# A change to a kernel

A Trainium2 kernel in Tile. Each change is traced through the code before it is run; then its result is given, and at the end why.

## The inputs

From the reference program:

~~~python
D_MODEL = 1024
BATCH = 1
SEQ = 2048
DEPTH = 1
DEC_BATCH = 8
DEC_SEQ = 1
PAST_LEN = 512
PAGE_SIZE = 128
D_MIX = D_MODEL
D_ATT = D_MIX // 2
D_CHK = D_MIX - D_ATT
HEAD_DIM = 64
N_HEADS = D_ATT // HEAD_DIM
CHUNK = 128
CH_GROUP = 128
N_GROUPS = D_CHK // CH_GROUP
Q_BLOCK = 128
EPS = 1e-6
SCALE = HEAD_DIM ** -0.5
SPLIT_IDX = (D_ATT, 2 * D_ATT, 3 * D_ATT, 3 * D_ATT + N_HEADS, 4 * D_ATT + N_HEADS,
             4 * D_ATT + N_HEADS + D_CHK, 4 * D_ATT + N_HEADS + 2 * D_CHK)
D_IN = 4 * D_ATT + N_HEADS + 3 * D_CHK
kernel_name = 'hymba_fox_chunk_gmlp_decode_step'
_drawn_inputs = setup_inputs
def setup_inputs(seed: int = 0) -> dict:
    key = jax.random.key(seed)
    ks = jax.random.split(key, 16)
    f32 = jnp.float32
    n_pages = PAST_LEN // PAGE_SIZE
    n_used = DEC_BATCH * n_pages
    n_phys = n_used + (n_used + 3) // 4
    nrm = jax.random.normal
    x_prompt = nrm(ks[0], (BATCH, SEQ, D_MODEL), f32)
    x_sample = nrm(ks[1], (DEC_BATCH, DEC_SEQ, D_MODEL), f32)
    cache_k = nrm(ks[2], (DEPTH, n_phys, PAGE_SIZE, N_HEADS, HEAD_DIM), f32)
    cache_v = nrm(ks[3], (DEPTH, n_phys, PAGE_SIZE, N_HEADS, HEAD_DIM), f32)
    cache_logf = jax.nn.log_sigmoid(3.0 + nrm(ks[4], (DEPTH, n_phys, PAGE_SIZE, N_HEADS), f32))
    page_table = jax.random.permutation(ks[5], n_phys)[:n_used].reshape(DEC_BATCH, n_pages).astype(jnp.int32)
    g_norm = 1.0 + 0.02 * nrm(ks[6], (DEPTH, D_MODEL), f32)
    w_in = nrm(ks[7], (DEPTH, D_MODEL, D_IN), f32) * D_MODEL ** -0.5
    b_f = 3.0 + 0.5 * nrm(ks[8], (DEPTH, N_HEADS), f32)
    g_q = 1.0 + 0.02 * nrm(ks[9], (DEPTH, HEAD_DIM), f32)
    g_k = 1.0 + 0.02 * nrm(ks[10], (DEPTH, HEAD_DIM), f32)
    g_v = 1.0 + 0.02 * nrm(ks[11], (DEPTH, D_CHK), f32)
    w_s = nrm(ks[12], (DEPTH, N_GROUPS, CHUNK, CHUNK), f32) * CHUNK ** -0.5
    b_s = 1.0 + 0.1 * nrm(ks[13], (DEPTH, N_GROUPS, CHUNK), f32)
    w_out = nrm(ks[14], (DEPTH, D_MIX, D_MODEL), f32) * D_MIX ** -0.5
    return {'x_prompt': x_prompt, 'x_sample': x_sample, 'cache_k': cache_k, 'cache_v': cache_v,
            'cache_logf': cache_logf, 'page_table': page_table, 'g_norm': g_norm, 'w_in': w_in,
            'b_f': b_f, 'g_q': g_q, 'g_k': g_k, 'g_v': g_v, 'w_s': w_s, 'b_s': b_s, 'w_out': w_out}
def setup_inputs(seed=0):
    import zlib
    import numpy as np
    out = dict(_drawn_inputs(seed))
    spreads = {}
    factors = {'cache_logf': 3.08, 'g_norm': 2.721, 'g_q': 25.047, 'g_v': 7.463}
    for name, (base, spread) in spreads.items():
        noise = np.random.default_rng([zlib.crc32(name.encode()), seed]).standard_normal(out[name].shape)
        drawn = base * np.exp(spread * noise) if base else spread * noise
        out[name] = __import__('jax').numpy.asarray(drawn.astype(out[name].dtype))
    for name, factor in factors.items():
        out[name] = (out[name] * factor).astype(out[name].dtype)
    return out
~~~

## The kernel

This version passes the check below. Parts that the changes do not touch are left out, as marked.

~~~python
from contextlib import ExitStack
import concourse.bass as bass
import concourse.tile as tile
from concourse import bass_utils, mybir
from concourse.masks import make_identity
from concourse._compat import with_exitstack
F32 = mybir.dt.float32
F32R = mybir.dt.float32r
BF16 = mybir.dt.bfloat16
I32 = mybir.dt.int32
AF = mybir.ActivationFunctionType
ALU = mybir.AluOpType
AX = mybir.AxisListType
PSUM = bass.MemoryType.PSUM
DRAM = bass.MemoryType.DRAM
P = 128
SEQ = 2048
D = 1024
KT = D // P
NT = SEQ // P
NH = 8
HD = 64
NG = 4
EPS = 1e-6
SCALE = HD ** -0.5
BIG = 1e30
DB = 8
NPG = 4
D_IN = 3592
OQ, OK, OV, OF = 0, 512, 1024, 1536
OZA, OU, OGV, OZC = 1544, 2056, 2568, 3080
NCP = 2
FILL = 0.38
LAG = 4600.0
AVLAG = 3
NPAIR = 5
WK = 10
FGAP = 1800.0
NSC = 2
NTP = 3
NAV = 2
KB0 = (0, 4, 12, 24)
QCS = (0, 1, 2, 3)
POOLSUM = (0, 1, 2, 3)
AHEAD = 0.6
QLEAD = 4
PRE = 1.2
DEC = (3300, 10000, 5000, 18000)
DSTART = 3
OAHEAD = 2
KORDER = (4, 5, 6, 7, 0, 1, 2, 3)
WOENG = ('act',)
OFIRST = 2
PAIRS = (14,)
TLAG = 1300.0
TLAG0 = 1300.0
ACLAG = 4000.0
@with_exitstack
def hymba_step(ctx, tc, x_prompt, x_sample, cache_k, cache_v, cache_logf, page_table, g_norm, w_in,
               b_f, g_q, g_k, g_v, w_s, b_s, w_out,
               y_prompt, y_sample, k_prompt, v_prompt, logf_prompt,
               k_sample, v_sample, logf_sample, gv_sample):
    nc = tc.nc
    n_phys = cache_k.shape[1]
    x = x_prompt[0]
    xs = x_sample.rearrange("b s d -> (b s) d")
    w = w_in[0]
    wo = w_out[0]
    y = y_prompt[0]
    ys = y_sample.rearrange("b s d -> (b s) d")
    k_out = k_prompt[0, 0].rearrange("s h d -> s (h d)")
    v_out = v_prompt[0, 0].rearrange("s h d -> s (h d)")
    lf_out = logf_prompt[0, 0]
    ks_out = k_sample[0].rearrange("b s h d -> (b s) (h d)")
    vs_out = v_sample[0].rearrange("b s h d -> (b s) (h d)")
    lfs_out = logf_sample[0].rearrange("b s h -> (b s) h")
    gvs_out = gv_sample[0].rearrange("b s g c -> (b s) (g c)")
    ck = cache_k[0].rearrange("n p h d -> n p (h d)")
    cv = cache_v[0].rearrange("n p h d -> n p (h d)")
    clf = cache_logf[0]
    const = ctx.enter_context(tc.tile_pool(name="const", bufs=1))
    big = ctx.enter_context(tc.tile_pool(name="big", bufs=16))
    med = ctx.enter_context(tc.tile_pool(name="med", bufs=11))
    wk = ctx.enter_context(tc.tile_pool(name="wk", bufs=WK))
    sm = ctx.enter_context(tc.tile_pool(name="sm", bufs=12))
    dr = ctx.enter_context(tc.tile_pool(name="dr", bufs=1, space=DRAM))
    cnt = [0]
    def tname(t):
        cnt[0] += 1
        return f"{t}_{cnt[0]}"
    def s8(dt=F32, t="s8"):
        return big.tile([P, 2048], dt, tag="s8", name=tname(t))
    def s4(dt=F32, t="s4"):
        return med.tile([P, D], dt, tag="s4", name=tname(t))
    def raw2():
        return med.tile([P, 512], F32, tag="raw", bufs=3, name=tname("raw"))
    def s2(dt=F32, t="s2"):
        return wk.tile([P, 512], dt, tag="t2", name=tname(t))
    def small(n):
        return sm.tile([P, 8], F32, tag="sm", name=tname("sm"))[:, :n]
    pool_of = {}
    def bank(tag, n=512):
        pool, bufs = pool_of[tag]
        return pool.tile([P, n], F32, tag=tag, bufs=bufs, name=tname(tag))
    class Pe:
        clock = 0.0
        waiting = []
        given = 0
        decode, steps = 1e12, None
    def pe(ns):
        Pe.clock += ns
    def later(ns, fn):
        Pe.given += 1
        Pe.waiting.append((Pe.clock + ns, Pe.given, fn))
        Pe.waiting.sort(key=lambda w_: w_[:2])
    def pump(all_=False):
        while Pe.waiting and (all_ or Pe.waiting[0][0] <= Pe.clock):
            Pe.waiting.pop(0)[2]()
        if not all_ and Pe.clock >= Pe.decode:
            Pe.decode = Pe.clock + (next(Pe.steps, None) or 1e12)
    def mm(out, lhsT, rhs, start, stop, ns):
        nc.tensor.matmul(out, lhsT, rhs, start=start, stop=stop)
        pe(ns)
    def transpose(out, in_, idn):
        nc.tensor.transpose(out, in_, idn)
        pe(109)
    ctx.enter_context(tc.manual_schedule(engines={mybir.EngineType.PE}))
    ident = const.tile([P, P], F32, name="ident")
    make_identity(nc, ident)
    identb = const.tile([P, P], BF16, name="identb")
    nc.vector.tensor_copy(identb, ident)
    maskf = s2(t="maskf")[:, :P]
    nc.gpsimd.memset(maskf, 0.0)
    nc.gpsimd.affine_select(maskf, maskf, pattern=[[-1, P]], compare_op=ALU.is_ge, fill=BIG,
                            base=0, channel_multiplier=1)
    maskb = const.tile([P, 2, P], BF16, name="maskb")
    nc.vector.tensor_copy(maskb[:, 0], maskf)
    maskg = s2(t="maskg")[:, :P]
    nc.gpsimd.memset(maskg, 0.0)
    nc.gpsimd.affine_select(maskg, maskg, pattern=[[1, P]], compare_op=ALU.is_ge, fill=BIG,
                            base=0, channel_multiplier=-1)
    nc.vector.tensor_copy(maskb[:, 1], maskg)
    mhalf = const.tile([P, 8], F32, name="mhalf")
    nc.gpsimd.memset(mhalf, -0.5)
    zero1 = const.tile([P, 1], F32, name="zero1")
    nc.gpsimd.memset(zero1, 0.0)
    pt_sb = const.tile([1, DB * NPG], I32, name="pt_sb")
    gT = const.tile([P, KT], F32, name="gT")
    nc.scalar.dma_start(gT, g_norm[0].rearrange("(k p) -> p k", p=P), allow_slow_non_contiguous=True)
    gqk = const.tile([P, 2, HD], F32, name="gqk")
    bfb = const.tile([P, NH], F32, name="bfb")
    gvT = const.tile([P, NG], F32, name="gvT")
    bsb = const.tile([P, NG, P], F32, name="bsb")
    w00 = const.tile([DB, NG], F32, name="w00")
    fz_all = const.tile([P, NT, NH], F32, name="fz_all")
    last = const.tile([NH, 4], F32, name="last")
    kbias = const.tile([P, NH, 40], F32, name="kbias")
    qref = const.tile([P, NH, 4], F32, name="qref")
    wst = s4(F32R, "wst").rearrange("s (g t) -> s g t", g=NG)
    hTs = const.tile([P, KT, 40], F32R, name="hTs")
    qk_hi = dr.tile([2 * 512, SEQ], F32, name="qk_hi")
    qk_lo = dr.tile([2 * 512, SEQ], F32, name="qk_lo")
    v_st = dr.tile([SEQ, NH, P], F32, name="v_st")
    mixT = dr.tile([512, SEQ], F32, name="mixT")
    mT = dr.tile([512, SEQ], F32, name="mT")
    zT = dr.tile([512, SEQ], F32, name="zT")
    aT = dr.tile([2, 512, SEQ], F32, name="aT")
    cT = dr.tile([NH, SEQ], F32, name="cT")
    rT = dr.tile([NH, SEQ], F32, name="rT")
    p_s = dr.tile([DB, D_IN], F32, name="p_s")
    q_s = dr.tile([DB, 512], F32, name="q_s")
    kept = dr.tile([P, 512], F32, name="kept")
    ones_d = dr.tile([2, SEQ], F32, name="ones_d")
    mrow = dr.tile([NH, 2, SEQ], F32, name="mrow")
    lastd = dr.tile([NH, 4], F32, name="lastd")
    tiny = dr.tile([3, DB, NH], F32, name="tiny")
    def rstd_of(ss, n, rows, inv_n):
        r = small(n)[:rows]
        nc.gpsimd.tensor_scalar(r, ss, inv_n, EPS, op0=ALU.mult, op1=ALU.add)
        nc.gpsimd.tensor_tensor(r, r, mhalf[:rows, :n], op=ALU.pow)
        return r
    def split(hi, lo, src, eng):
        if eng == "act":
            nc.scalar.copy(hi, src)
        elif eng == "dve":
            nc.vector.tensor_copy(hi, src)
        else:
            nc.gpsimd.tensor_scalar(hi, src, 1.0, 0.0, op0=ALU.mult, op1=ALU.add)
        nc.vector.tensor_tensor(lo, src, hi.bitcast(F32), op=ALU.subtract)
    def split_weights(hi, lo, src, g, eng):
        if eng == "act":
            nc.scalar.activation(hi, src, AF.Copy, scale=g)
        else:
            nc.gpsimd.tensor_scalar(hi, src, g, 0.0, op0=ALU.mult, op1=ALU.add)
        nc.vector.scalar_tensor_tensor(lo, src, g, hi.bitcast(F32), op0=ALU.mult, op1=ALU.subtract)
    def log_sigmoid(out, z, rows, n, take):
        a, b, c, e = (take(n)[:rows] for _ in range(4))
        nc.vector.tensor_scalar(a, z, -1.0, None, op0=ALU.mult)
        nc.vector.tensor_tensor(a, a, z, op=ALU.min)
        nc.scalar.activation(e, a, AF.Exp, bias=zero1[:rows])
        nc.vector.tensor_scalar(b, e, 2.0, None, op0=ALU.add)
        nc.vector.reciprocal(b, b)
        nc.vector.tensor_tensor(b, b, e, op=ALU.mult)
        nc.vector.tensor_tensor(a, b, b, op=ALU.mult)
        nc.vector.tensor_scalar(c, a, 1.0 / 17.0, None, op0=ALU.mult)
        for k in range(15, 1, -2):
            nc.vector.scalar_tensor_tensor(c, c, 1.0 / k, a, op0=ALU.add, op1=ALU.mult)
        nc.vector.tensor_scalar(b, b, 2.0, None, op0=ALU.mult)
        nc.vector.scalar_tensor_tensor(c, c, 1.0, b, op0=ALU.add, op1=ALU.mult)
        nc.vector.scalar_tensor_tensor(out, z, 0.0, c, op0=ALU.min, op1=ALU.subtract)
    def load_unit(segs, raws=None):
        n = sum(m for _, m in segs)
        out = []
        for k in range(KT):
            if k % 2 == 0:
                hi, lo = (s4(F32R, t)[:, :2 * n].rearrange("p (k f) -> p k f", k=2) for t in ("wh", "wl"))
            raw = (raws[k] if raws else raw2())[:, :n]
            c0 = 0
            for (o, m) in segs:
                nc.sync.dma_start(raw[:, c0:c0 + m], w[k * P:(k + 1) * P, o:o + m])
                c0 += m
            split_weights(hi[:, k % 2], lo[:, k % 2], raw, gT[:, k:k + 1], "pool" if k % 2 else "act")
            out.append((hi[:, k % 2], lo[:, k % 2]))
        return out
    hT = []
    def norm_tile(xa, xv, rows=P):
        nc.sync.dma_start(xv, xa)
        junk = wk.tile([P, D], BF16, tag="t2", name=tname("junk"))[:rows]
        ss = small(1)[:rows]
        nc.scalar.activation(junk, xv, AF.Square, bias=zero1[:rows], accum_out=ss)
        r = rstd_of(ss, 1, rows, 1.0 / D)
        nc.vector.tensor_scalar(xv, xv, r, None, op0=ALU.mult)
        return xv
    xpair = {}
    def norm_prompt(i):
        if i < NT - 4:
            if i % 2 == 0:
                xpair[i // 2] = s8(t="xp")
            xv = xpair[i // 2][:, (i % 2) * D:(i % 2 + 1) * D]
        else:
            xv = s4(t="xt")
        return norm_tile(x[i * P:(i + 1) * P], xv)
    def turn_tile(i, hv):
        c, j = i // 4, i % 4
        if j == 0:
            hT.append([tuple(s8(F32R, t).rearrange("p (k t) -> p k t", k=4) for t in ("hh", "hl"))
                       for _ in range(2)])
        for b in range(2):
            hi, lo = hT[c][b]
            pt = bank("tp")
            for k in range(4):
                kk = 4 * b + k
                transpose(pt[:, k * P:(k + 1) * P], hv[:, kk * P:(kk + 1) * P], ident)
            p3 = pt.rearrange("p (k t) -> p k t", k=4)
            sl = (slice(None), slice(None), slice(j * P, (j + 1) * P))
            split(hi[sl], lo[sl], p3, "act")
    def turn_sample(hv):
        pt = bank("tp")
        for k in range(KT):
            transpose(pt[:, k * DB:(k + 1) * DB], hv[:, k * P:(k + 1) * P], ident[:DB, :DB])
        p3 = pt[:, :KT * DB].rearrange("p (k t) -> p k t", k=KT)
        nc.vector.memset(hTs.bitcast(F32), 0.0)
        split(hTs[:, :, 0:DB], hTs[:, :, 32:32 + DB], p3, "act")
    def together(*gens):
        gens = list(gens)
        while gens:
            for g in list(gens):
                if next(g, None) is None:
                    gens.remove(g)
                else:
                    pump()
    def tok_products(unit, n, i):
        t = slice((i % 4) * P, (i % 4 + 1) * P)
        po = bank("acc")
        for k in range(KT):
            wh, wl = unit[k]
            hi, lo = (a[:, k % 4, t] for a in hT[i // 4][k // 4])
            mm(po[:, :n], hi, wh, k == 0, False, n * 0.422)
            mm(po[:, :n], hi, wl, False, False, n * 0.422)
            mm(po[:, :n], lo, wh, False, k == KT - 1, n * 0.422)
            yield 1
        return po
    def sample_products(unit, n, segs):
        po = bank("acc")
        for k in range(KT):
            wh, wl = unit[k]
            mm(po[:40, :n], hTs[:, k], wh, k == 0, False, n * 0.422)
            mm(po[:40, :n], hTs[:, k], wl, False, k == KT - 1, n * 0.422)
            yield 1
        t = s2()
        nc.scalar.copy(t[:DB, :n], po[32:32 + DB, :n])
        nc.vector.tensor_tensor(t[:DB, :n], t[:DB, :n], po[:DB, :n], op=ALU.add)
        c0 = 0
        for (o, m) in segs:
            nc.gpsimd.dma_start(p_s[:, o:o + m], t[:DB, c0:c0 + m])
            c0 += m
    def normed(src, n, width, rows=P):
        sq = s2(t="sq")[:rows, :n * width]
        nc.scalar.activation(sq, src, AF.Square, bias=zero1[:rows])
        ss = small(n)[:rows]
        nc.vector.tensor_reduce(ss, sq.rearrange("p (n d) -> p n d", n=n), axis=AX.X, op=ALU.add)
        r = rstd_of(ss, n, rows, 1.0 / width)
        o = s2(t="nrm")[:rows]
        ov = o[:, :n * width].rearrange("p (n d) -> p n d", n=n)
        nc.vector.tensor_tensor(ov, src.rearrange("p (n d) -> p n d", n=n),
                                r.unsqueeze(2).to_broadcast([rows, n, width]), op=ALU.mult)
        return o, ov
    def mul_g(ov, a, b, gap, width, rows=P):
        nc.vector.tensor_tensor(ov[:, a:b], ov[:, a:b], gap.unsqueeze(1).to_broadcast([rows, b - a, width]),
                                op=ALU.mult)
    def qkv_tile(u, unit, i):
        po = yield from tok_products(unit, 392 if u == 3 else 384, i)
        t0 = i * P
        hs = list(range(6 * u, 6 * u + 6))
        nq = len([h for h in hs if h < 8])
        nk = len([h for h in hs if 8 <= h < 16])
        nv = len([h for h in hs if h >= 16])
        m = nq + nk
        if m:
            o, ov = normed(po[:, :m * HD], m, HD)
            if nq:
                mul_g(ov, 0, nq, gqk[:, 0], HD)
            if nk:
                mul_g(ov, nq, m, gqk[:, 1], HD)
                h0 = hs[nq] - 8
                nc.sync.dma_start(k_out[t0:t0 + P, h0 * HD:(h0 + nk) * HD], o[:, nq * HD:m * HD])
            cols = m * HD
            f0 = hs[0] * HD
            def turn():
                pt = bank("tp")
                for j in range(m // 2):
                    transpose(pt[:, j * P:(j + 1) * P], o[:, j * P:(j + 1) * P], ident)
                hi, lo = s2(F32R, "qkh")[:, :cols], s2(F32R, "qkl")[:, :cols]
                split(hi, lo, pt[:, :cols], "act")
                for src, dst in ((hi, qk_hi), (lo, qk_lo)):
                    nc.sync.dma_start(dst[f0:f0 + cols, t0:t0 + P].rearrange("(j p) t -> p j t", p=P),
                                      src.rearrange("p (j t) -> p j t", t=P).bitcast(F32))
            later(LAG, turn)
        if nv:
            c0 = m * HD
            h0 = hs[m] - 16
            vo = s2(t="vo")
            nc.scalar.copy(vo[:, :nv * HD], po[:, c0:c0 + nv * HD])
            nc.sync.dma_start(v_out[t0:t0 + P, h0 * HD:(h0 + nv) * HD], vo[:, :nv * HD])
            for a in range(0, nv, 4):
                b = min(nv, a + 4)
                sv = s2(F32R, "vs")[:, :(b - a) * P].rearrange("p (n e) -> p n e", e=P)
                pv = po[:, c0 + a * HD:c0 + b * HD].rearrange("p (n d) -> p n d", d=HD)
                split(sv[:, :, :HD], sv[:, :, HD:], pv, "act")
                nc.sync.dma_start(v_st[t0:t0 + P, h0 + a:h0 + b], sv.bitcast(F32))
        if u == 3:
            nc.vector.tensor_tensor(fz_all[:, i], po[:, 384:392], bfb, op=ALU.add)
    def gv_tile(unit, i):
        po = yield from tok_products(unit, 512, i)
        o, ov = normed(po, NG, P)
        hi, lo = s2(F32R, "gvh"), s2(F32R, "gvl")
        split(hi, lo, o, "act")
        def mix():
            mx = s2(t="mx")
            mx3 = mx.rearrange("c (g t) -> c g t", g=NG)
            for b in range(2):
                pm = bank("pm").rearrange("c (g t) -> c g t", g=2)
                for g2 in range(2):
                    g = 2 * b + g2
                    mm(pm[:, g2], hi[:, g * P:(g + 1) * P], wst[:, g], True, False, 109)
                    mm(pm[:, g2], lo[:, g * P:(g + 1) * P], wst[:, g], False, True, 109)
                for g2 in range(2):
                    g = 2 * b + g2
                    nc.vector.scalar_tensor_tensor(mx3[:, g], pm[:, g2, :P], gvT[:, g:g + 1], bsb[:, g],
                                                   op0=ALU.mult, op1=ALU.add)
                    nc.vector.scalar_tensor_tensor(mx3[:, g], pm[:, g2, P:], gvT[:, g:g + 1], mx3[:, g],
                                                   op0=ALU.mult, op1=ALU.add)
            nc.sync.dma_start(mixT[:, i * P:(i + 1) * P].rearrange("(g c) t -> c g t", c=P), mx3)
        later(LAG, mix)
    def feat_steps(po, unit, f0, cp):
        for k in range(KT):
            wh, wl = unit[k]
            a, b = wh[:, f0:f0 + P], wl[:, f0:f0 + P]
            hi, lo = (t[:, k % 4] for t in hT[cp][k // 4])
            mm(po, a, hi, k == 0, False, 216)
            mm(po, a, lo, False, False, 216)
            mm(po, b, hi, False, k == KT - 1, 216)
            yield 648
    def twice_silu(po):
        th, sz = s2(t="th"), s2(t="sz")
        nc.scalar.activation(th, po, AF.Tanh, bias=zero1, scale=0.5)
        nc.vector.scalar_tensor_tensor(sz, th, 1.0, po, op0=ALU.add, op1=ALU.mult)
        return sz
    def cols_of(t, f, cp):
        return t[f * P:(f + 1) * P, cp * 512:(cp + 1) * 512]
    def u_steps(unit, f0, f, cp, tag, mx):
        nc.sync.dma_start(mx, cols_of(mixT, f, cp))
        po = bank(tag)
        yield from feat_steps(po, unit, f0, cp)
        nc.vector.scalar_tensor_tensor(mx, mx, 0.5, po, op0=ALU.mult, op1=ALU.mult)
    def zc_steps(unit, f0, f, cp, tag, mx):
        po = bank(tag)
        yield from feat_steps(po, unit, f0, cp)
        sz = twice_silu(po)
        nc.gpsimd.tensor_tensor(mx, mx, sz, op=ALU.mult)
        nc.sync.dma_start(cols_of(mT, f, cp), mx)
    def za_steps(unit, f0, f, cp, tag):
        po = bank(tag)
        yield from feat_steps(po, unit, f0, cp)
        nc.sync.dma_start(cols_of(zT, f, cp), twice_silu(po))
    def gates():
        css = []
        on = s2(t="on")[:8]
        nc.vector.memset(on, 1.0)
        nc.sync.dma_start(ones_d.rearrange("r (n t) -> (r n) t", n=4), on)
        ones8 = s2(t="ones8")[:NH]
        nc.vector.memset(ones8, 1.0)
        lf = s2(t="lf")[:, :NT * NH]
        log_sigmoid(lf, fz_all.rearrange("p n h -> p (n h)"), P, NT * NH, lambda n: s2(t="lsig")[:, :n])
        lf3 = lf.rearrange("p (n h) -> p n h", h=NH)
        nc.sync.dma_start(lf_out.rearrange("(n p) h -> p n h", p=P), lf3, allow_slow_non_contiguous=True)
        def turn():
            for b in range(4):
                pt = bank("tp")
                for j in range(4):
                    transpose(pt[:NH, j * P:(j + 1) * P], lf3[:, 4 * b + j], ident)
                lT, cs = s2(t="lT")[:NH], s2(t="cs")[:NH]
                nc.scalar.copy(lT, pt[:NH])
                nc.vector.tensor_tensor_scan(cs, ones8, lT, 0.0 if b == 0 else last[:, b - 1:b],
                                             op0=ALU.mult, op1=ALU.add)
                nc.vector.tensor_copy(last[:, b:b + 1], cs[:, 511:512])
                nc.sync.dma_start(cT[:, b * 512:(b + 1) * 512], cs)
                css.append(cs)
            later(8000, turn_back)
        def turn_back():
            nc.sync.dma_start(lastd, last)
            nc.vector.memset(qref, 0.0)
            nc.sync.dma_start(qref[:, :, 1:4], lastd[:, 0:3].partition_broadcast(P),
                              allow_slow_non_contiguous=True)
            pt = bank("tp")
            for n in range(NT):
                transpose(pt[:, n * NH:(n + 1) * NH], css[n // 4][:, (n % 4) * P:(n % 4 + 1) * P], ident[:NH, :NH])
            cK = pt[:, :NT * NH].rearrange("p (n h) -> p h n", h=NH)
            for c in range(4):
                o, n = KB0[c], 4 * c + 4
                nc.vector.tensor_tensor(kbias[:, :, o:o + n], qref[:, :, c:c + 1].to_broadcast([P, NH, n]),
                                        cK[:, :, :n], op=ALU.subtract)
        later(8000, turn)
    B = DB
    BH = DB * NH
    am_s = dr.tile([B, D], F32, name="am_s")
    z_s = dr.tile([B, 512], F32, name="z_s")
    o_s = dr.tile([B, 512], F32, name="o_s")
    def silu2(z):
        th = s2(t="th")[:B]
        nc.scalar.activation(th, z, AF.Tanh, bias=zero1[:B], scale=0.5)
        nc.vector.scalar_tensor_tensor(th, th, 1.0, z, op0=ALU.add, op1=ALU.mult)
        return th
    def from_ps(o, n=512):
        t = s2(t="ps")[:B, :n]
        nc.sync.dma_start(t, p_s[:, o:o + n])
        return t
    def decode_gate():
        gvn, _ = normed(from_ps(OGV), NG, P, rows=B)
        gvb = s2(t="gvb")[:B]
        nc.sync.dma_start(gvb, g_v[0].partition_broadcast(B))
        nc.vector.tensor_tensor(gvn, gvn, gvb, op=ALU.mult)
        nc.sync.dma_start(gvs_out, gvn)
        m2 = s2(t="m2")[:B]
        m3 = m2.rearrange("p (g c) -> p g c", g=NG)
# ... lines 466 to 495 left out
    def page_loads(b, gs, jobs):
        prev = dmas.pop(0)
        for g in gs:
            at = pt_sb[0:1, b * NPG + g:b * NPG + g + 1]
            with (tc.issue_after(prev.ins) if prev is not None else ExitStack()):
                reg = nc.sync.value_load(at, min_val=0, max_val=n_phys - 1)
            for src, dst in jobs:
                ins = nc.sync.dma_start(dst(g), src[bass.ds(reg, 1)].rearrange("o p f -> (o p) f"))
        dmas.append(ins)
    def gates_and_scores(t):
        return (t[:, i * NPG * BH:(i + 1) * NPG * BH].rearrange("p (n m) -> p n m", n=NPG) for i in range(2))
    def decode_scores():
        keep = s2(t="keep")
        lfp, sc = gates_and_scores(keep)
        for b in range(B):
# ... lines 511 to 513 left out
            for g in range(NPG):
                kb = s2(t="kb")
                page_loads(b, (g,), [(ck, lambda g: kb), (clf, lambda g: lfp[:, g, hs])])
                nc.gpsimd.tensor_tensor(kb, kb, qb, op=ALU.mult)
                nc.vector.tensor_reduce(sc[:, g, hs], kb.rearrange("p (n d) -> p n d", n=NH), axis=AX.X, op=ALU.add)
                yield DEC[0]
        nc.sync.dma_start(kept, keep)
    def decode_attention():
# ... lines 522 to 557 left out
        onef, oner = keep[:, 768:776], const.tile([P, 8], F32R, name="oner")
        nc.vector.memset(onef, 1.0)
        nc.vector.tensor_copy(oner, onef)
        for b in range(B):
            hs = slice(b * NH, (b + 1) * NH)
            vb = s8(t="vb").rearrange("p (g f) -> p g f", g=NPG)
            page_loads(b, range(NPG), [(cv, lambda g: vb[:, g])])
            v4 = vb.rearrange("p g (n d) -> p g n d", n=NH)
            nc.vector.tensor_tensor(v4, v4, prT[:, :, hs].unsqueeze(3).to_broadcast([P, NPG, NH, HD]), op=ALU.mult)
# ... lines 567 to 571 left out
            def summed(b=b, hi=hi, lo=lo):
                po = bank("tp")
                mm(po[:8], oner, hi, True, False, 216)
                mm(po[:8], oner, lo, False, True, 216)
                t = s2(t="ob")[:1]
                nc.scalar.copy(t, po[:1])
                nc.sync.dma_start(o_s[b:b + 1], t)
            later(DEC[3], summed)
            yield DEC[2]
    def decode_out():
# ... lines 582 to 618 left out
    def fill_weights(o):
        hi, lo = (s4(F32R, t).rearrange("p (k f) -> p k f", k=KT) for t in ("fh", "fl"))
        for half in range(2):
            raw = raw2().rearrange("p (k f) -> p k f", k=4)
            nc.sync.dma_start(raw, w[half * 512:(half + 1) * 512, o:o + P].rearrange("(k p) f -> p k f", p=P))
            for k in range(4):
                kk = 4 * half + k
                nc.gpsimd.tensor_scalar(raw[:, k], raw[:, k], gT[:, kk:kk + 1], 0.0, op0=ALU.mult, op1=ALU.add)
            sl = slice(4 * half, 4 * half + 4)
            nc.gpsimd.tensor_scalar(hi[:, sl], raw, 1.0, 0.0, op0=ALU.mult, op1=ALU.add)
            nc.gpsimd.tensor_tensor(lo[:, sl], raw, hi[:, sl].bitcast(F32), op=ALU.subtract)
        return [(hi[:, k], lo[:, k]) for k in range(KT)]
    def filler():
# ... lines 632 to 634 left out
        for n, (o, f) in enumerate(jobs):
            unit = nxt
            if n + 1 < len(jobs):
                nxt = fill_weights(jobs[n + 1][0])
            for cp in range(NCP, 4):
                if n % 3 == 0:
                    yield from za_steps(unit, 0, f, cp, "fl")
                elif n % 3 == 1:
                    mxs[cp] = s2(t="mxu")
                    yield from u_steps(unit, 0, f, cp, "fl", mxs[cp])
                else:
                    yield from zc_steps(unit, 0, f, cp, "fl", mxs.pop(cp))
                yield 0
    def fillers():
        yield from filler()
        while "k2" not in heads.get(NH - 1, {}):
            yield -1
        load_out_weights()
        yield from out_tiles()
    fgen = fillers()
    debt, hold = [0.0], [0.0]
    def fill(ns):
        debt[0] += ns
        while debt[0] > 0 and Pe.clock >= hold[0]:
            got = next(fgen, None)
            if got is None or got < 0:
                debt[0] = 0.0
                return
            if got == 0:
                hold[0] = Pe.clock + FGAP
            debt[0] -= got
    def load_keys(h):
        k1, nb = s8(F32R, "k1"), s8(t="nb")
        b = 512 + h * HD
        nc.sync.dma_start(k1[:HD].bitcast(F32), qk_hi[b:b + HD])
        nc.sync.dma_start(k1[HD:].bitcast(F32), qk_lo[b:b + HD])
        nc.sync.dma_start(nb, cT[h].partition_broadcast(P))
        return dict(h=h, k1=k1, nb=nb)
    def load_values(hd):
        k2, vst = s8(F32R, "k2"), s8(F32R, "vst")
        h = hd["h"]
        b = 512 + h * HD
        nc.sync.dma_start(k2[:HD].bitcast(F32), qk_hi[b:b + HD])
        nc.sync.dma_start(k2[HD:HD + 2].bitcast(F32), ones_d)
        v3 = vst.rearrange("p (n e) -> p n e", e=P)
        nc.sync.dma_start(v3.bitcast(F32), v_st[:, h].rearrange("(n p) e -> p n e", p=P))
        hd.update(k2=k2, vst=v3)
    def pieces(nk):
        n = (nk + 511) // 512
        if nk % n == 0 and (nk // n) % 2 == 0 and nk // n >= 256:
            return [(a * (nk // n), nk // n) for a in range(n)]
        return [(a * 512, min(512, nk - a * 512)) for a in range(n)]
    def load_queries(h, c):
        while (h, c) not in shifted:
            if next(mgen, None) is None:
                pump(all_=True)
        t = s4(F32R, "q2")
        a, cs = h * HD, slice(c * 512, (c + 1) * 512)
        nc.sync.dma_start(t[:HD, :512].bitcast(F32), qk_hi[a:a + HD, cs])
        nc.sync.dma_start(t[HD:, :512].bitcast(F32), qk_hi[a:a + HD, cs])
        nc.sync.dma_start(t[:HD, 512:].bitcast(F32), qk_lo[a:a + HD, cs])
        nc.sync.dma_start(t[HD:HD + 2, 512:].bitcast(F32), mrow[h, :, cs])
        return t
    def load_hi(h, c):
        t = s4(F32R, "q1")
        a, cs = h * HD, slice(c * 1024, (c + 1) * 1024)
        nc.sync.dma_start(t[:HD].bitcast(F32), qk_hi[a:a + HD, cs])
        nc.sync.dma_start(t[HD:].bitcast(F32), qk_hi[a:a + HD, cs])
        return t
    def maxima(hd):
        h = hd["h"]
        mn = sm.tile([P, NT], F32, tag="mn", bufs=2, name=tname("mn"))
        nxt = load_hi(h, 0)
        for c in range(2):
# ... lines 709 to 711 left out
            for i in range(8 * c, 8 * c + 8):
                part = small(4)
                cut = pieces((i + 1) * P)
                for n, (c0, m) in enumerate(cut):
                    sp = bank("tp")[:, :m]
                    end = n == len(cut) - 1
                    mm(sp, q[:, (i % 8) * P:(i % 8 + 1) * P], hd["k1"][:, c0:c0 + m], True, not end, max(m, 256) * 0.422)
                    if end:
                        mm(sp[:, m - P:], identb, maskb[:, 0], False, True, 56)
                    nc.vector.tensor_tensor_reduce(out=sp, in0=sp, in1=hd["nb"][:, c0:c0 + m], scale=1.0,
                                                   scalar=(3.0e38 if n == 0 else part[:, n - 1:n]),
# ... lines 723 to 728 left out
    def shifts(h, c, mn):
        mx = sm.tile([P, 2, 4], F32R, tag="mx", bufs=2, name=tname("mx"))
# ... lines 731 to 734 left out
        nc.vector.tensor_tensor(mx[:, 1], md, mx[:, 0].bitcast(F32), op=ALU.subtract)
        def turn():
            shifted.add((h, c))
            pt = bank("tp")
            transpose(pt[:8, :P], mx.rearrange("p r n -> p (r n)").bitcast(F32), ident)
            t = s2(t="mt")[:8, :P]
            nc.scalar.copy(t, pt[:8, :P])
            for r in range(2):
                nc.sync.dma_start(mrow[h, r, c * 512:(c + 1) * 512].rearrange("(n p) -> n p", p=P), t[4 * r:4 * r + 4])
        later(1500, turn)
    avq = []
    def run_av(keep):
        while len(avq) > keep:
            avq.pop(0)()
    due = {}
    nt = [0]
    qload = {}
    def flush(slot, fn=None):
        if slot in due and fn in (None, due[slot]):
            due.pop(slot)()
    def values(hd):
        h = hd["h"]
        for at, c in enumerate(QCS):
            q = qload.pop((h, c))
            acc = accs[at % 2]
            st = {}
            for kt in range(4 * c + 4):
# ... lines 762 to 768 left out
                ks = slice(kt * P, (kt + 1) * P)
                mm(sp[:, n0:], hd["k1"][:, ks], q[:, n0:512], True, False, ns)
                if kt >= 4 * c:
                    mm(sp[:, n0:n0 + P], identb, maskb[:, 1], False, False, 56)
                mm(sp[:, n0:], hd["k2"][:HD + 2, ks], q[:HD + 2, 512 + n0:], False, True, ns)
                if kt == 0:
                    flush(at % 2)
# ... lines 776 to 783 left out
                def step(kt=kt, hi=hi, lo=lo, n0=n0, ns=ns, acc=acc, c=c, st=st, at=at):
# ... lines 785 to 789 left out
                    if fin:
# ... lines 791 to 795 left out
                        def add_up():
# ... lines 797 to 802 left out
                            def done():
                                pt = bank("tp")
                                transpose(pt[:4, :P], rs, ident)
                                t = s2(t="rt")[:4, :P]
                                nc.scalar.copy(t, pt[:4, :P])
                                nc.sync.dma_start(rT[h, c * 512:(c + 1) * 512].rearrange("(n p) -> n p", p=P), t)
                                if h == NH - 1:
                                    finished[0] += 1
                                    for i in range(OFIRST if finished[0] == 1 else 0):
                                        prepare(i)
                            later(2000, done)
                        due[at % 2] = add_up
                        later(ACLAG, lambda: flush(at % 2, add_up))
                avq.append(step)
                c0 = Pe.clock
                run_av(AVLAG)
                yield 2 * ns + Pe.clock - c0
    MT = 17408 * 0.422
    VT = 17408 * 0.422 * 4
    heads = {}
    def all_maxima():
        for h in range(NH):
            yield from maxima(heads[h])
            if h + 1 < NH:
                load_values(heads[h + 1])
    wo_hl = []
    def load_out_weights():
        wo_hl.extend((t[:, :D], t[:, D:]) for t in [s8(F32R, "wo") for _ in range(KT)])
        for b in range(2):
            for k in KORDER:
                hi, lo = (t[:, b * 512:(b + 1) * 512] for t in wo_hl[k])
                raw = raw2()
                nc.sync.dma_start(raw, wo[k * P:(k + 1) * P, b * 512:(b + 1) * 512])
                split(hi, lo, raw, WOENG[k % len(WOENG)])
    def rows_of(t, t0):
        return t[:, t0:t0 + P].rearrange("(k p) t -> p k t", p=P)
# ... lines 839 to 856 left out
        split(hi[:, :4], lo[:, :4], a4, "act")
        return hi, lo
    def out_products(i, hi, lo, tags):
        xy = s4(t="xy")
        nc.sync.dma_start(xy, x[i * P:(i + 1) * P])
        for f in range(2):
            fs = slice(f * 512, (f + 1) * 512)
            po = bank(tags[f])
            for n, k in enumerate(KORDER):
                wh, wl = wo_hl[k]
                mm(po, hi[:, k], wh[:, fs], n == 0, False, 216)
                mm(po, hi[:, k], wl[:, fs], False, False, 216)
                mm(po, lo[:, k], wh[:, fs], False, n == KT - 1, 216)
                yield 648
            nc.vector.tensor_tensor(xy[:, fs], xy[:, fs], po, op=ALU.add)
        nc.sync.dma_start(y[i * P:(i + 1) * P], xy)
    finished = [0]
    ins = {}
    def prepare(i):
        if i < NT and i not in ins and finished[0] > i // 4:
            ins[i] = out_inputs(i)
    last_phase = [False]
    def out_tiles():
        am = gs = None
        for i in range(NT):
            prepare(i)
            while i not in ins :
                yield -1
                prepare(i)
            for n in range(1, OAHEAD + 1):
                prepare(i + n)
            if i == DSTART:
                Pe.decode, Pe.steps = Pe.clock, decode_attention()
                decode_gate()
            if i == 13:
                for _ in Pe.steps:
                    pass
                pump(all_=True)
                am = decode_out()
            if i == 14:
                gs = out_sample(am)
                next(gs)
            yield from out_products(i, *ins.pop(i), ("sc", "av") if last_phase[0] else ("fl", "fl"))
            if i == 14:
                next(gs, None)
    mgen = all_maxima()
    SEGS = [[(0, 384)], [(384, 384)], [(768, 384)], [(1152, 392)],
            [(OGV, 512)], [(OU, 256), (OZC, 256)], [(OU + 256, 256), (OZC + 256, 256)], [(OZA, 512)]]
    WID = [sum(m for _, m in s) for s in SEGS]
    order = [3, 0, 1, 2, 4, 5, 6, 7]
    with ExitStack() as p1:
        psa = p1.enter_context(tc.tile_pool(name="psa", bufs=2, space=PSUM, reuse_waits="tile"))
        pool_of.update(acc=(psa, 4), tp=(psa, 2), pm=(psa, 2))
        normd = {0: norm_prompt(0)}
        raws = [s8(t="wraw") for _ in range(2)]
        units = {order[0]: load_unit(SEGS[order[0]], [raws[k // 4][:, (k % 4) * 512:(k % 4 + 1) * 512]
                                                      for k in range(KT)])}
        normd[1] = norm_prompt(1)
        nc.sync.dma_start(pt_sb, page_table.rearrange("b n -> (b n)").unsqueeze(0))
        nc.sync.dma_start(gqk[:, 0], g_q[0].partition_broadcast(P))
        nc.sync.dma_start(gqk[:, 1], g_k[0].partition_broadcast(P))
        nc.vector.tensor_scalar(gqk[:, 0], gqk[:, 0], -SCALE, None, op0=ALU.mult)
        nc.sync.dma_start(bfb, b_f[0].partition_broadcast(P))
        nc.sync.dma_start(gvT, g_v[0].rearrange("(g c) -> c g", g=NG), allow_slow_non_contiguous=True)
        nc.sync.dma_start(bsb.rearrange("p g t -> p (g t)"),
                            b_s[0].rearrange("g t -> (g t)").partition_broadcast(P))
        nc.sync.dma_start(w00, w_s[0][:, 0, 0].partition_broadcast(DB), allow_slow_non_contiguous=True)
        wsr = s2(t="wsr")
        wsr3 = wsr.rearrange("t (g s) -> t g s", g=NG)
        nc.gpsimd.dma_start(wsr3, w_s[0].rearrange("g t s -> t g s"))
        nc.gpsimd.affine_select(wsr3, wsr3, pattern=[[0, NG], [-1, P]], compare_op=ALU.is_ge, fill=0.0,
                                base=0, channel_multiplier=1)
        def mix_weights():
            wsp = bank("tp")
            for g in range(NG):
                transpose(wsp[:, g * P:(g + 1) * P], wsr[:, g * P:(g + 1) * P], ident)
            wsp3 = wsp.rearrange("s (g t) -> s g t", g=NG)
            split(wst[:, :, :P], wst[:, :, P:], wsp3, "act")
        for pos, u in enumerate(order):
            unit = units.pop(u)
            nxt = order[pos + 1] if pos + 1 < len(order) else None
            group = []
            if u <= 4:
                for i in range(NT):
                    if pos == 0:
                        if i == 0:
                            turn_tile(0, normd.pop(0))
                        if i + 2 < NT:
                            normd[i + 2] = norm_prompt(i + 2)
                        elif i + 2 == NT:
                            normd["s"] = norm_tile(xs, s4(t="xt")[:DB], DB)
                        if i + 1 < NT:
                            later(TLAG if i else TLAG0, lambda i=i: turn_tile(i + 1, normd.pop(i + 1)))
                        else:
                            turn_sample(normd.pop("s"))
                        if i == 3:
                            mix_weights()
                    group.append(qkv_tile(u, unit, i) if u <= 3 else gv_tile(unit, i))
                    if i == NT - 1:
                        group.append(sample_products(unit, WID[u], SEGS[u]))
                    if i not in (PAIRS if pos else (NT - 2,)):
                        together(*group)
                        group = []
                    if i == (NT - 2 if pos == 0 else 7):
                        units[nxt] = load_unit(SEGS[nxt])
                if u == 3:
                    gates()
            else:
                for cp in range(NCP):
                    for f in range(2):
                        if u < 7:
                            mx = s2(t="mxu")
                            of = 2 * (u - 5) + f
                            group = [u_steps(unit, f * P, of, cp, "acc", mx),
                                     zc_steps(unit, 256 + f * P, of, cp, "acc", mx)]
                        else:
                            group = [za_steps(unit, g * P, g, cp, "acc") for g in (2 * f, 2 * f + 1)]
                        if cp == NCP - 1 and f == 1:
                            group.append(sample_products(unit, WID[u], SEGS[u]))
                        together(*group)
                    if u == 5 and cp == 0:
                        decode_qk()
                        Pe.decode, Pe.steps = Pe.clock + 10000, decode_scores()
                    if u == 7 and cp == 0:
                        heads[0] = load_keys(0)
                        load_values(heads[0])
                    if cp == 0 and nxt is not None:
                        units[nxt] = load_unit(SEGS[nxt])
        for _ in Pe.steps:
            pass
        pump(all_=True)
    psb = ctx.enter_context(tc.tile_pool(name="psb", bufs=1, space=PSUM, reuse_waits="tile"))
    pool_of.update(sc=(psb, NSC), tp=(psb, NTP), av=(psb, NAV), fl=(psb, 1))
    aux = s8(F32R, "aux")
    ring = [aux[:, :D], aux[:, D:]] + [s4(F32R, "pair") for _ in range(NPAIR - 2)]
    accs = [s2(t="acc") for _ in range(2)]
    mdone = 0.0
    while mdone < AHEAD * MT:
        c = next(mgen)
        mdone += c
        fill(c * PRE)
        pump()
    qload[0, QCS[0]] = load_queries(0, QCS[0])
    for h in range(NH):
        if h + 1 < NH:
            heads[h + 1] = load_keys(h + 1)
        vdone = 0.0
        for c in values(heads[h]):
            vdone += c
            fill(c * FILL)
            pump()
            while mdone / MT < min(h + vdone / VT + AHEAD, NH):
                m = next(mgen, None)
                if m is None:
                    mdone = NH * MT
                    break
                mdone += m
                fill(m * FILL)
                pump()
    run_av(0)
    pump(all_=True)
    hold[0] = 0.0
    last_phase[0] = True
    for _ in fgen:
        pump()
_INS = ['x_prompt', 'x_sample', 'cache_k', 'cache_v', 'cache_logf', 'page_table', 'g_norm', 'w_in',
        'b_f', 'g_q', 'g_k', 'g_v', 'w_s', 'b_s', 'w_out']
_OUTS = [((1, 2048, 1024), 'float32'), ((8, 1, 1024), 'float32'), ((1, 1, 2048, 8, 64), 'float32'),
         ((1, 1, 2048, 8, 64), 'float32'), ((1, 1, 2048, 8), 'float32'), ((1, 8, 1, 8, 64), 'float32'),
         ((1, 8, 1, 8, 64), 'float32'), ((1, 8, 1, 8), 'float32'), ((1, 8, 1, 4, 128), 'float32')]
def kernel(**inputs):
    import numpy as _np
    import concourse.bacc as _bacc
    import concourse.tile as _tile
    from concourse import mybir as _mybir
    from concourse.bass_utils import run_bass_kernel_spmd as _run
    nc = _bacc.Bacc("TRN2", target_bir_lowering=False, num_devices=1)
    arrays, args = {}, []
    for name in _INS:
        a = _np.ascontiguousarray(inputs[name])
        arrays[f"in_{name}_dram"] = a
        args.append(nc.dram_tensor(f"in_{name}_dram", a.shape, _mybir.dt.from_np(a.dtype), kind="ExternalInput").ap())
    for i, (shape, dtype) in enumerate(_OUTS):
        dt = _mybir.dt.from_np(_np.dtype(dtype))
        args.append(nc.dram_tensor(f"out_{i}_dram", shape, dt, kind="ExternalOutput").ap())
    with _tile.TileContext(nc, schedule_with_timeline_sim=True) as tc:
        hymba_step(tc, *args)
    r = _run(nc, [arrays], core_ids=[0])
    return tuple(r.results[0][f"out_{i}_dram"] for i in range(len(_OUTS)))
~~~

## The check

Each version is built for the chip and then run in the instruction-level simulator with its race detector on. The run must end, and the outputs must be finite and agree with the reference within bounds. A version can fail by a data race, a semaphore race, a deadlock, NaN or inf, wrong values, a read of memory that it has not written, or a refusal by the build. The simulator fills memory that was never written with NaN and refuses most reads of bytes that still belong to an earlier tile. Tile gives a tile its slot at its first write; tiles of one tag take their slots in the order in which the code first writes them, while other ready work may be reordered; a deadlock over slots is found when the kernel is built. The race detector takes semaphore waits and drains, with what follows from them, as order. Queue order serves between TensorE's matmuls and transposes, except in the row-tile case below; on another engine it does not order a compute instruction's write after an earlier compute instruction's read, whatever the distance. It also counts as data races, when nothing orders them, two engines on one PSUM bank and 32-partition quadrant, reads included; two matmuls from different row tiles of one tiling mode into one bank and quadrant; and two Pool instructions in which different Q7 cores both read or both write the same 16 partitions, the cores being counted from each operand's start partition. A wait on an engine's compute instruction covers its earlier compute instructions. Most reads of SBUF or PSUM bytes last written under another tensor's name are refused, padding included.

## Change 1, to the kernel above

~~~diff
--- before.py
+++ after.py
@@ -52,6 +52,8 @@
 WOENG = ('act',)
 OFIRST = 2
 PAIRS = (14,)
+SLAG = 2000.0
+LAG2 = [0.0] * 14 + [1000.0, 3500.0]
 TLAG = 1300.0
 TLAG0 = 1300.0
 ACLAG = 4000.0
@@ -263,6 +265,10 @@
         split(hTs[:, :, 0:DB], hTs[:, :, 32:32 + DB], p3, "act")
     def together(*gens):
         gens = list(gens)
+        for r in range(2 * (len(gens) == 3)):
+            for g in gens[:2]:
+                next(g)
+                pump()
         while gens:
             for g in list(gens):
                 if next(g, None) is None:
@@ -335,7 +341,7 @@
                 for src, dst in ((hi, qk_hi), (lo, qk_lo)):
                     nc.sync.dma_start(dst[f0:f0 + cols, t0:t0 + P].rearrange("(j p) t -> p j t", p=P),
                                       src.rearrange("p (j t) -> p j t", t=P).bitcast(F32))
-            later(LAG, turn)
+            later(LAG + LAG2[i], turn)
         if nv:
             c0 = m * HD
             h0 = hs[m] - 16
@@ -371,7 +377,7 @@
                     nc.vector.scalar_tensor_tensor(mx3[:, g], pm[:, g2, P:], gvT[:, g:g + 1], mx3[:, g],
                                                    op0=ALU.mult, op1=ALU.add)
             nc.sync.dma_start(mixT[:, i * P:(i + 1) * P].rearrange("(g c) t -> c g t", c=P), mx3)
-        later(LAG, mix)
+        later(LAG + LAG2[i], mix)
     def feat_steps(po, unit, f0, cp):
         for k in range(KT):
             wh, wl = unit[k]
@@ -948,7 +954,7 @@
                         if i + 1 < NT:
                             later(TLAG if i else TLAG0, lambda i=i: turn_tile(i + 1, normd.pop(i + 1)))
                         else:
-                            turn_sample(normd.pop("s"))
+                            later(SLAG, lambda: turn_sample(normd.pop("s")))
                         if i == 3:
                             mix_weights()
                     group.append(qkv_tile(u, unit, i) if u <= 3 else gv_tile(unit, i))
~~~

### Trace

1. The hunks, in order.
 - Constants: `SLAG = 2000.0`, and `LAG2` with 16 entries, zero for tiles 0 to 13, then 1000 and 3500.
 - `together`: with exactly three generators, two rounds of `next` on the first two, each followed by `pump()`, before the ordinary round robin. Touches the order of matmuls into `acc` banks.
 - `qkv_tile`: `turn` is delayed by `LAG2[i]`. Touches `tp` banks and `t2` tiles `o`, `qkh`, `qkl`.
 - `gv_tile`: `mix` is delayed likewise. Touches `pm` banks and `t2` tiles.
 - First unit, i = 15: `turn_sample` goes from an immediate call to `later(SLAG, ...)`. Touches `hTs`, one `tp` bank, and the value of `Pe.clock`.

2. Constants. `LAG2` has 14 + 2 = 16 = NT entries, so `LAG2[i]` is in range for i = 0 to 15.

3. Who writes `hTs` before `sample_products` reads it? Only `turn_sample`. The group at pos 0, i = 15 is needed. With pos = 0, the tuple `(NT - 2,)` holds 14, so i = 14 runs no `together`. The group at i = 15 is tile 14, tile 15 and the sample: three generators, so the lead applies.

4. Clock at that group. Let T be `Pe.clock` at the start of i = 14. There `later(TLAG if i else TLAG0, ...)` queues `turn_tile(15)` for T + 1300. Generators are lazy, and `load_unit` at i = 14 issues no PE work, so the clock is still T at i = 15. Now `turn_sample` is queued for T + 2000, and it adds nothing to the clock either.

5. Other queued work at T: order[0] is u = 3, so `hs` is 18 to 23, all values; m = 0 and no `turn` is queued. `turn_tile(14)` was due at 1300 inside tile 13's eight steps and has run. Only the two jobs of step 4 wait.

6. Lead, round 0. One step for u = 3 costs 3 × 392 × 0.422 = 496 ns.
 - `next` on tile 14: clock T + 496. `pump()`: 1300 is not reached, so nothing runs.
 - `next` on tile 15: `tok_products` executes `hi, lo = (a[:, k % 4, t] for a in hT[i // 4][k // 4])` with k = 0, t = 384:512, and issues three matmuls on `hT[3][0]`. Clock T + 993.

7. Have columns 384:512 of `hT[3][0]` been written? `turn_tile(12)` made the tiles, and 12, 13, 14 wrote columns 0:384. The only writer of 384:512 is `split(hi[sl], lo[sl], p3, "act")` with j = 3, in `turn_tile(15)`. It has not been called.

8. When does it run? Round 0's second `pump()` sees 993 < 1300. Round 1, tile 14: 1489, and `pump()` runs `turn_tile(15)`, which is after the three matmuls in program order. Tile's dependency for the later write is then write-after-read; nothing makes the matmuls wait for values that come later. PE is under `manual_schedule`, so its order is as written.

9. Does the earlier order close this? Before the change `turn_sample` ran at once with 8 × 109 = 872 ns. Tile 14's first step brought the clock to 1368 ≥ 1300, and `pump()` ran `turn_tile(15)` before tile 15's first step. The changed hunk removed exactly those 872 ns, so the old protection has gone.

10. What do those bytes hold? Tag `s8` has 16 slots. Up to `hT[3]` there are 6 `xp`, 2 `wraw` and 16 `hT` tiles, 24 in all, so the tiles of `hT[3]`, among the last written, take reused slots. The columns hold an earlier tile's data. Were a slot fresh, they would be unwritten. Either is a refused read.

11. Returning to `hTs`: in round 1, `turn_tile(15)` lifts the clock to 1489 + 872 = 2361, so `pump()` goes on to `turn_sample`, due at 2000. `sample_products` starts after the lead, so `hTs` is written first. This place holds.

12. The lead at other groups. At later positions every token tile is turned, so tile 15's early steps read written columns. For u = 5 and 6, `u_steps` stays ahead of `zc_steps`, so its last write of `mx` is still issued before the product in `zc_steps`. Four `acc` banks cover three generators.

13. `LAG2`: tile 15's `turn` waits 8100 ns, keeping `o` in a `t2` slot of ten while the next unit's tiles take slots. Whether the slot order closes a cycle cannot be totalled quickly, and this would come in a later unit than step 6.

14. Weighing. The read in step 6 follows from fixed clock arithmetic in every schedule: 496 < 1300, and no other job moves the clock. It comes in the first unit, before any effect of `LAG2`. The forecast is a refused read of bytes in `hT[3]` not yet written under that tile.

Verdict before the run: it reads memory that it has not written, or goes out of bounds (chance of passing: 4 in 100).

### Result

The version read memory that it had not written, or went out of bounds.

~~~text
RuntimeError: Attempt to read data for sbuf tensor hh_147_903 (id: 132) accessed memory that's potentially conflicting with
  - xp_47_333 (line 94, id: 61)
~~~

## Trying a fix

Step 6 found it: hh_147_903 (id 132) is the first tile of hT[3][0], and xp_47_333 (line 94, id 61) is the slot's earlier owner. The repair must issue turn_tile(15) before tile 15's first product; its queue time does that without touching SLAG or the lead.

~~~diff
--- before.py
+++ after.py
@@ -953,5 +953,6 @@
                             normd["s"] = norm_tile(xs, s4(t="xt")[:DB], DB)
                         if i + 1 < NT:
-                            later(TLAG if i else TLAG0, lambda i=i: turn_tile(i + 1, normd.pop(i + 1)))
+                            later(0.0 if i == NT - 2 else TLAG if i else TLAG0,
+                                  lambda i=i: turn_tile(i + 1, normd.pop(i + 1)))
                         else:
                             later(SLAG, lambda: turn_sample(normd.pop("s")))
~~~

The first pump of the last group follows tile 14's first step, and turn_tile(15), now due at T, runs there, ahead of tile 15. The clock goes 496, 1368, 1864, 2360, so turn_sample still runs in round 1, before sample_products. Slot orders of s4 and tp stay as before. The risk left is a second fault from LAG2, whose longer life of o and gvh in the ten t2 slots was hidden; a rough count finds no cycle. Chance of passing: 87 in 100.

The patched version passed the check.

The run confirms the cure: `turn_tile(15)` is issued after tile 14's first step, its old place, before tile 15 reads. It was not run on a chip. The patch adds no wait and gives up only that job's 1300 ns on the hand-kept clock; `SLAG`, the lead and `LAG2` stay, none tested alone. That `hh_147_903` is "the first tile of hT[3][0]" is likely, not shown by the message. The printed code shows no other place to mend.

## Why change 1 failed

The deciding rule comes from the code's order: a read issued before its write gets the older bytes, and Tile makes the later write wait for the read, never the reverse. In the passing kernel the immediate `turn_sample` added 8 × 109 = 872 ns, so tile 14's first step reached T + 1368 and its `pump()` turned tile 15 in time. A chip would be harmed too (not run): the matmuls would multiply older tiles' data.

The trace in hindsight. Steps 6 to 9 decided the case, and they hold. Step 10's count of 24 tiles over 16 slots foretold a reused slot. Step 13 left the slot pressure from `LAG2` open; the patched version keeps `LAG2` unaltered and passed, so no deadlock arises from it there. Step 11's order for `hTs` survives as well: `turn_sample` still runs in round 1 of the lead, before `sample_products` starts. Leaving out the lead alone would not have cured the fault, since plain round robin reaches tile 15's first step at T + 496, also before 1300.

To carry over. When work that advances a hand-kept issue clock is itself deferred, recompute when every other job queued on that clock comes due, and check that each job writing an operand still runs before the first step that reads it.
